# A change to a kernel

A Trainium2 kernel in Tile. Each change is traced through the code before it is run; then its result is given, and at the end why.

## The inputs

From the reference program:

~~~python
D_MODEL = 1024
BATCH = 1
SEQ = 256
DEPTH = 2
DEC_BATCH = 8
DEC_SEQ = 4
PAST_LEN = 1024
PAGE_SIZE = 128
HEAD_DIM = 64
MIX_WIDTH = D_MODEL
SGU_WIDTH = MIX_WIDTH // 4
SGU_GROUPS = 4
SGU_GROUP_DIM = SGU_WIDTH // SGU_GROUPS
ATT_WIDTH = MIX_WIDTH - SGU_WIDTH
N_ATT_HEADS = ATT_WIDTH // HEAD_DIM
DIL_PATTERNS = ((128, 1), (512, 4), (2048, 16))
HEADS_PER_PATTERN = N_ATT_HEADS // len(DIL_PATTERNS)
ROT_DIM = HEAD_DIM // 4
ROPE_THETA = 500000.0
CHUNK = 128
QBLOCK = 128
N_MEM = 256
MEM_HEADS = 4
MEM_HEAD_DIM = D_MODEL // MEM_HEADS
D_FF = 4 * D_MODEL
IN_COLS = 3 * ATT_WIDTH + 2 * SGU_WIDTH
DEEPNORM_ALPHA = (2 * DEPTH) ** 0.25
DEEPNORM_BETA = (8 * DEPTH) ** -0.25
LN_EPS = 1e-5
NEG = -1e30
kernel_name = 'hymba_style_dilated_attn_chunk_sgu_deepnorm_step'
_first_inputs = setup_inputs
_narrow_inputs = setup_inputs
~~~

The reference program's inputs, by name, type and shape:

~~~text
x_prompt: float32 [1, 256, 1024]
x_sample: float32 [8, 4, 1024]
cache_kv_w128: float32 [2, 8, 128, 2, 4, 64]
cache_kv_w512: float32 [2, 8, 512, 2, 4, 64]
cache_kv_w2048: float32 [2, 8, 1024, 2, 4, 64]
cache_mem_kv: float32 [2, 8, 256, 2, 4, 256]
mem_prompt: float32 [1, 256, 1024]
w_in: float32 [2, 1024, 2816]
sgu_ln_g: float32 [2, 256]
sgu_ln_b: float32 [2, 256]
w_spatial: float32 [2, 4, 128, 128]
b_spatial: float32 [2, 4, 128]
w_mix_out: float32 [2, 1024, 1024]
ln1_g: float32 [2, 1024]
ln1_b: float32 [2, 1024]
w_xq: float32 [2, 1024, 1024]
w_xkv: float32 [2, 1024, 2048]
w_xo: float32 [2, 1024, 1024]
ln2_g: float32 [2, 1024]
ln2_b: float32 [2, 1024]
w_up: float32 [2, 1024, 4096]
w_down: float32 [2, 4096, 1024]
ln3_g: float32 [2, 1024]
ln3_b: float32 [2, 1024]
~~~

## The kernel

This version passes the check below. Parts that the changes do not touch are left out, as marked.

~~~python
from contextlib import ExitStack
import numpy as np
import concourse.bass as bass
import concourse.tile as tile
from concourse import mybir
from concourse.bass_utils import run_bass_kernel_spmd
F32 = mybir.dt.float32
F32R = mybir.dt.float32r
AF = mybir.ActivationFunctionType
ALU = mybir.AluOpType
AX = mybir.AxisListType
D = 1024
SEQ = 256
NB = 8
NT = 4
NS = NB * NT
TOK = SEQ + NS
DEPTH = 2
PAST = 1024
KT = 8
ATT = 768
ALPHA = (2 * DEPTH) ** 0.25
EPS = 1e-5
NEG = -1e30
EXP_LN = "natural_log_exp_and_others"
GELU_C = float(np.sqrt(2.0 / np.pi))
C_ID, C_ONE, C_MQ, C_MD, C_BD, C_RC, C_RS, C_RP, C_END = 0, 128, 256, 1024, 1440, 1472, 1760, 2048, 2080
def constants():
    c = np.zeros((128, C_END), np.float32)
    c[:, C_ID:C_ID + 128] = np.eye(128)
    c[:, C_ONE:C_ONE + 128] = 1.0 / D
    dist = 128 + np.arange(128)[:, None] - np.arange(256)[None, :]
    for g, (win, dil) in enumerate(((128, 1), (512, 4), (2048, 16))):
        ok = (dist >= 0) & (dist <= win) & (dist % dil == 0)
        c[:, C_MQ + 256 * g:C_MQ + 256 * (g + 1)] = np.where(ok, 0.0, NEG)
    r = np.arange(128)
    t, b = r // 32, (r % 32) // 4
    c[:, C_MD:C_MD + 128] = np.where(np.arange(128)[None, :] >= t[:, None], 0.0, NEG)
    n = np.arange(32)
    nb, nt = n // 4, n % 4
    same = nb[None, :] == b[:, None]
    for g in range(3):
        seen = nt[None, :] <= t[:, None] if g == 0 else nt[None, :] == t[:, None]
        c[:, C_MD + 320 + 32 * g:C_MD + 352 + 32 * g] = np.where(same & seen, 0.0, NEG)
    c[:32, C_BD:C_BD + 32] = nb[:, None] == nb[None, :]
    pos = np.concatenate([np.arange(SEQ), PAST + np.tile(np.arange(NT), NB)]).astype(np.float32)
    inv = (500000.0 ** (-np.arange(8) / 8.0)).astype(np.float32)
    ang = (pos[:, None] * inv[None, :]).astype(np.float32).astype(np.float64)
    cos, sin = np.cos(ang).T, np.sin(ang).T
    c[:, C_RC:C_RC + TOK] = 1.0
    for h in (0, 64):
        c[h:h + 8, C_RC:C_RC + TOK] = cos
        c[h + 8:h + 16, C_RC:C_RC + TOK] = cos
        c[h:h + 8, C_RS:C_RS + TOK] = -sin
        c[h + 8:h + 16, C_RS:C_RS + TOK] = sin
    c[:, C_RP:C_RP + 32] = np.arange(128)[:, None] == nt[None, :]
    return c
class Null:
    def __getattr__(self, name):
        return self
    def __call__(self, *a, **k):
        return self
    def __getitem__(self, i):
        return self
    def __enter__(self):
        return self
    def __exit__(self, *a):
        return False
class Stream:
    def __init__(self, pool, nc, tag, shape, bufs, order, source, recording):
        self.pool, self.nc, self.tag, self.shape, self.bufs = pool, nc, tag, shape, bufs
        self.order, self.source, self.recording = order, source, recording
        self.issued, self.pos, self.tiles = 0, 0, {}
    def issue(self, n=1):
        if self.recording:
            return
        while n and self.issued < min(len(self.order), max(self.pos - 1, 0) + self.bufs):
            t = self.pool.tile(self.shape, F32, name=self.tag, tag=self.tag, bufs=self.bufs)
# ... lines 79 to 83 left out
    def request(self, key, ahead):
        i = self.pos
        self.pos += 1
        if self.recording:
            self.order.append(key)
            return self.pool.tile(self.shape, F32)
# ... lines 90 to 92 left out
class Tasks:
    def __init__(self):
        self.now = 0.0
        self.flags = {}
        self.bg = []
    def flag(self, name, latency=1200.0):
        self.flags[name] = self.now + latency
    def add(self, gen, prio=5, wait=None, delay=0.0):
        self.bg.append([prio, wait if wait else self.now + delay, gen])
        self.bg.sort(key=lambda e: e[0])
    def ready(self, e):
        return self.flags.get(e[1], 1e18) if isinstance(e[1], str) else e[1]
    def step(self, stall=False):
        todo = [e for e in self.bg if self.ready(e) <= self.now]
        if not todo:
            if not stall or not self.bg:
                return None
            todo = [min(self.bg, key=self.ready)]
            assert self.ready(todo[0]) < 1e17, "all tasks wait"
            self.now = self.ready(todo[0])
        e = todo[0]
# ... lines 114 to 123 left out
        return r[0]
    def run(self, main, rate, until=None):
        credit = 0.0
        for cost in main:
            credit = min(credit + cost * rate, 4000.0)
            while credit > 0:
                r = self.step()
                if r is None:
                    break
                credit -= r
            if until is not None and until in self.flags:
                break
    def drain(self):
        while self.bg:
            self.step(True)
def build(ctx, tc, I, O, worder, corder, recording):
    nc = tc.nc
    V, S, G, T = nc.vector, nc.scalar, nc.gpsimd, nc.tensor
    sb = ctx.enter_context(tc.tile_pool(name="sb", bufs=1))
    pp = ctx.enter_context(tc.tile_pool(name="pp", bufs=1, space=bass.MemoryType.PSUM))
    def slot(shape, dt=F32, name="slot"):
        return sb.tile(shape, dt, name=name, tag="slot", bufs=8)
    def etile(name="e", w=TOK):
        return sb.tile([128, w], F32, name=name, tag="e", bufs=6)
    def ptile(w, name="p3"):
        return sb.tile([128, w], F32, name=name, tag="p3", bufs=3)
    def small(w, name="sm"):
        return sb.tile([128, w], F32, name=name, tag="small", bufs=12)
    def lnt(name):
        return sb.tile([128, TOK], F32, name=name, tag="ln" + name)
    def stg(name="stg"):
        return sb.tile([128, 512], F32, name=name, tag="stg", bufs=2)
    def acc(name="acc"):
        return pp.tile([128, 512], F32, name=name, tag="acc", bufs=3)
    def tr(name="tr"):
        return pp.tile([128, 512], F32, name=name, tag="tr", bufs=3)
    def dec(name="dec"):
        return pp.tile([128, 512], F32, name=name, tag="dec", bufs=2)
    def wsrc(t, key):
        name, l, k0, c0 = key
        return [(t, I[name][l, k0:k0 + 1024, c0:c0 + 256].rearrange("(k p) n -> p k n", p=128))]
    def csrc(t, key):
        name, l, i, kv = key
        if name == "mem":
# ... lines 168 to 170 left out
        dst = t.rearrange("p (t c) -> p t c", t=4)
# ... lines 172 to 185 left out
        pos = 0
        done = 0
        parts = {}
    W = Weights()
    W.parts = {}
    def split_to(j):
        while W.done <= min(j, 2 * len(worder) - 1):
            k = W.done
            if k % 2 == 0:
                W.raw = ws.request(worder[k // 2], 1)
                cs.issue(1)
            raw = W.raw[:, :, 128 * (k % 2):128 * (k % 2) + 128]
            h = sb.tile([128, KT, 128], F32R, name="wh", tag="wh", bufs=3)
            lo = sb.tile([128, KT, 128], F32R, name="wl", tag="wl", bufs=3)
            S.activation(h, raw, AF.Copy)
            V.tensor_sub(lo, raw, h.bitcast(F32))
            W.parts[k] = (h, lo)
            W.done += 1
    def weights(n, key, look):
        i = W.pos
        W.pos += n
        if recording:
            for j in range(i, i + n):
                if j % 2 == 0:
                    worder.append(key)
            return [(nc, nc)] * n
        split_to(i + look)
        return [W.parts.pop(j) for j in range(i, i + n)]
    def mm3(ps, wt, H, L, k, first, last):
        wh, wl = wt
        T.matmul(ps, wh[:, k], H[:, k], start=first, stop=False)
        T.matmul(ps, wh[:, k], L[:, k], start=False, stop=False)
        T.matmul(ps, wl[:, k], H[:, k], start=False, stop=last)
    def linear(name, l, k0, tiles, H, L, N, evac, first_group=False):
        n = 0
        for i, c in enumerate(tiles):
            key = (name, l, k0, 256 * c)
            if i == 0 and first_group:
                pair = weights(2, key, 2)
                ps = [acc(), acc()]
                for k in range(KT):
                    for a in range(2):
                        mm3(ps[a][:, :N], pair[a], H, L, k, k == 0, k == KT - 1)
                tasks.now += 48 * (N * 0.4167 + 3)
                for a in range(2):
                    evac(2 * c + a, ps[a][:, :N])
                yield 48 * (N * 0.4167 + 3)
                continue
            for a in range(2):
                (wt,) = weights(1, key, 2)
                ps = acc()
                for k in range(KT):
                    mm3(ps[:, :N], wt, H, L, k, k == 0, k == KT - 1)
                tasks.now += 24 * (N * 0.4167 + 3)
                evac(2 * c + a, ps[:, :N])
                yield 24 * (N * 0.4167 + 3)
    const = sb.tile([128, C_END], F32, name="const")
    nc.sync.dma_start(out=const[:, 0:C_MQ], in_=I["const"][:, 0:C_MQ])
    ident = const[:, C_ID:C_ID + 128]
    ones = const[:, C_ONE:C_ONE + 128]
    mq = const[:, C_MQ:C_MQ + 768].rearrange("p (g k) -> p g k", g=3)
    md = const[:, C_MD:C_MD + 416]
# ... lines 248 to 258 left out
    lnr = sb.tile([96, 128], F32, name="lnr")
# ... lines 260 to 264 left out
    zq = sb.tile([128, 2304], F32, name="zq")
    zp = [sb.tile([128, 1184], F32, name=f"zp{i}") for i in range(2)]
    z2 = sb.tile([128, 640], F32, name="z2")
    zn = sb.tile([128, 2, 128], F32, name="zn")
# ... lines 269 to 272 left out
    V.memset(zn, 0.0)
    def diag(z, base, outer, n_outer, inner, n_inner, last=1):
        v = z[:, base:base + outer * n_outer] if base + outer * n_outer <= z.shape[1] else None
        assert v is not None
# ... lines 277 to 280 left out
    xres = sb.tile([128, KT, TOK], F32, name="xres")
    xH = slot([128, KT, TOK], F32R, name="xH")
    xL = slot([128, KT, TOK], F32R, name="xL")
    for n in range(KT):
        ps = tr()
# ... lines 286 to 290 left out
    tasks = Tasks()
    S.preload_act_table_set(EXP_LN)
    lnp = sb.tile([128, 96], F32, name="lnp")
    def norm_parameters():
        p0 = tr()
        T.transpose(p0[:, 0:96], lnr[0:96, :], ident[0:96, 0:96])
        S.copy(lnp, p0[:, 0:96])
        yield 110, 0
    def lncol(j, a, l, n):
        c = 32 * j + 16 * a + 8 * l + n
        return lnp[:, c:c + 1]
    def scaled_input():
        for n in range(KT):
            G.tensor_add(xres[:, n], xH[:, n].bitcast(F32), xL[:, n].bitcast(F32))
            G.tensor_scalar(xres[:, n], xres[:, n], ALPHA, None, op0=ALU.mult)
            yield 0, 2000
    tasks.add(scaled_input(), 6, delay=10000)
    tasks.add(norm_parameters(), 6, delay=30000)
    class LN:
        def __init__(self):
            self.s, self.q, self.c = lnt("s"), lnt("q"), lnt("c")
            self.done, self.centered = [], False
            self.sums = []
        def sums_of(self, n):
            e = etile("sq")
            S.activation(e, xres[:, n], AF.Square)
            if n == 7:
                self.e7 = e
                return
            self.sums.append((xres[:, n], e))
            if len(self.sums) == 2:
                (x0, e0), (x1, e1) = self.sums
                G.tensor_add(self.s, x0, x1)
                G.tensor_add(self.q, e0, e1)
            elif len(self.sums) > 2:
                G.tensor_add(self.s, self.s, xres[:, n])
                G.tensor_add(self.q, self.q, e)
        def add(self, n, ps):
            V.tensor_add(xres[:, n], xres[:, n], ps)
            if self.centered:
                self.shift()
                self.sums_of(n)
            else:
                self.done.append(n)
            if n == 1:
                G.tensor_add(self.s, xres[:, 0], xres[:, 1])
                tasks.add(self.center(), 0, delay=1500)
# ... lines 338 to 348 left out
        def shift(self):
            if self.next < KT:
                k = self.next
                G.tensor_sub(xres[:, k], xres[:, k], self.c)
                self.next += 1
        def finish(self, j, l, H, L, last=None, flag=None):
            pd, pq = tr(), tr()
            T.matmul(pd[:, :TOK], ones, self.s, start=True, stop=False)
            T.matmul(pq[:, :TOK], ones, self.q, start=True, stop=False)
            T.matmul(pd[:, :TOK], ones, xres[:, 7], start=False, stop=True)
            T.matmul(pq[:, :TOK], ones, self.e7, start=False, stop=True)
            self.pd, self.pq = pd[:, :TOK], pq[:, :TOK]
            yield from self.apply(j, l, H, L, last)
            if flag:
                tasks.flag(flag, 0.0)
        def apply(self, j, l, H, L, last=None):
            yield 2000, 0
            m2, rstd = self.c, self.q
            S.activation(m2, self.pd, AF.Square)
            S.activation(self.s, self.pd, AF.Copy)
            V.scalar_tensor_tensor(out=m2, in0=self.pq, scalar=EPS, in1=m2, op0=ALU.add, op1=ALU.subtract)
            S.activation(m2, m2, AF.Ln)
            S.activation(rstd, m2, AF.Exp, scale=-0.5)
            yield 0, 2500
            y = {}
            for i in range(KT + 2):
                if i < KT:
                    y[i] = etile("y")
                    if i in (0, 1, 4):
                        V.tensor_sub(y[i], xres[:, i], self.pd)
                    else:
                        G.tensor_sub(y[i], xres[:, i], self.s)
                n = i - 1
                if 0 <= n < KT:
                    V.scalar_tensor_tensor(out=y[n], in0=y[n], scalar=lncol(j, 0, l, n), in1=rstd,
                                           op0=ALU.mult, op1=ALU.mult)
                    dst = H if last is None else last
                    S.activation(dst[:, n], y[n], AF.Identity, bias=lncol(j, 1, l, n))
                n = i - 2
                if n >= 0 and last is None:
                    V.scalar_tensor_tensor(out=L[:, n], in0=y[n], scalar=lncol(j, 1, l, n),
                                           in1=H[:, n].bitcast(F32), op0=ALU.add, op1=ALU.subtract)
                    G.tensor_scalar(xres[:, n], y.pop(n), lncol(j, 1, l, n), ALPHA, op0=ALU.add, op1=ALU.mult)
                yield 0, 900
    def gelu2(dst, ps):
        e = etile("ge")
        S.activation(e, ps, AF.Square)
        V.tensor_scalar(e, e, 0.044715 * GELU_C, GELU_C, op0=ALU.mult, op1=ALU.add)
        V.tensor_mul(e, e, ps)
        S.activation(e, e, AF.Tanh)
        V.scalar_tensor_tensor(out=dst, in0=e, scalar=1.0, in1=ps, op0=ALU.add, op1=ALU.mult)
    SWAP = list(range(8, 16)) + list(range(8)) + list(range(16, 32))
    def rope(dst, ps):
        e, f = etile("ro"), etile("ro")
        V.stream_shuffle(out=f, in_=ps, mask=SWAP)
        V.tensor_mul(e, ps, rope_c)
        G.tensor_mul(f, f, rope_s)
        G.tensor_add(dst, e, f)
    P_OUT = ["kv_w128_prompt", "kv_w512_prompt", "kv_w2048_prompt"]
    S_OUT = ["kv_w128_sample", "kv_w512_sample", "kv_w2048_sample"]
    def layer(l, xH, xL):
        tasks.flags.clear()
        flag = tasks.flag
        qT = slot([128, 6, TOK], name="qT")
        kT = slot([128, 6, TOK], name="kT")
        vn = slot([128, 2304], name="vn")
        misc = slot([128, 2304], name="misc")
        vs = vn[0:32, 1536:2304]
        u2 = misc[:, 0:576].rearrange("p (a t) -> p a t", a=2)
        gg = misc[:, 576:1152].rearrange("p (a t) -> p a t", a=2)
        gn = misc[:, 1152:1920].rearrange("p (a t) -> p a t", a=3)
        sgb = sb.tile([128, 2, 256], F32, name="sgb")
# ... lines 421 to 424 left out
        bsp = sb.tile([128, 2, 128], F32, name="bsp")
# ... lines 426 to 428 left out
        wst = sb.tile([128, 4, 128], F32, name="wst")
        wbd = sb.tile([32, 4, 32], F32, name="wbd")
        def spatial_weights():
            wm = wsn.rearrange("p (g s) -> p g s", g=4)
            G.affine_select(out=wm, in_=wm, pattern=[[0, 4], [-1, 128]], compare_op=ALU.is_ge,
                            fill=0.0, base=0, channel_multiplier=1)
            ps = tr()
            for g in range(4):
                T.transpose(ps[:, 128 * g:128 * g + 128], wsn[:, 128 * g:128 * g + 128], ident)
            S.copy(wst.rearrange("p g t -> p (g t)"), ps)
            yield 450, 2500
            ps = tr()
            T.matmul(ps[0:32, 0:128], const[:, C_RP:C_RP + 32],
                     wst[:, :, None, 0:4].to_broadcast([128, 4, 8, 4]), start=True, stop=True)
            V.tensor_mul(wbd, ps[0:32, 0:128].rearrange("p (g t) -> p g t", g=4),
                         bd[:, None, :].to_broadcast([32, 4, 32]))
            yield 300, 0
        def evac_in(n, ps):
            if n >= 20:
                gelu2(gg[:, n - 20], ps)
                flag(f"gate{n - 20}")
                if n == 21:
                    S.preload_act_table_set(EXP_LN)
            elif n >= 18:
                gelu2(u2[:, n - 18], ps)
            elif n < 6:
                rope(qT[:, n], ps)
                flag(f"q{n}", 3500)
            elif n < 12:
                rope(kT[:, n - 6], ps)
                flag(f"k{n - 6}", 3500)
            else:
                g, a = divmod(n - 12, 2)
                vt[g, a] = etile("vt")
                S.copy(vt[g, a], ps)
                flag(f"v{n - 12}")
        vt = {}
        def natural(g, kv):
# ... lines 467 to 472 left out
            p4 = ps.rearrange("p (t c) -> p t c", t=2)
            if kv:
                dst = vn[:, 0:1536].rearrange("p (t c) -> p t c", t=2)[:, :, 256 * g:256 * g + 256]
            else:
                dst = stg().rearrange("p (t c) -> p t c", t=2)
            S.copy(dst, p4)
            o = O[P_OUT[g]]
            if g == 0:
                nc.sync.dma_start(out=o[l, 0, :, kv].rearrange("p h d -> p (h d)"), in_=dst[:, 1])
            else:
                nc.sync.dma_start(out=o[l, 0, :, kv].rearrange("(t p) h d -> p t (h d)", p=128), in_=dst)
            yield 450, 0
            ps = tr()
            for a in range(2):
                T.transpose(ps[0:32, 128 * a:128 * a + 128], src(a)[:, 256:288], ident)
            if kv:
                dst = vs[:, 256 * g:256 * g + 256]
            else:
                dst = sb.tile([32, 256], F32, name="ks", tag="ks", bufs=1)
            V.tensor_copy(dst, ps[0:32, 0:256])
            nc.sync.dma_start(out=O[S_OUT[g]][l, :, :, kv].rearrange("b t h d -> (b t) (h d)"), in_=dst)
            if kv:
                flag(f"vn{g}")
            yield 220, 0
        att = {}
        def gate_norm():
            yield "gate1"
            ps = tr()
            for tt in range(2):
                for a in range(2):
                    T.transpose(ps[:, 256 * tt + 128 * a:256 * tt + 128 * a + 128],
                                gg[:, a, 128 * tt:128 * tt + 128], ident)
            S.activation(gn[:, 0:2], ps.rearrange("p (t c) -> p t c", t=2), AF.Copy, scale=0.5)
            ps = tr()
            for a in range(2):
                T.transpose(ps[0:32, 128 * a:128 * a + 128], gg[:, a, 256:288], ident)
            S.activation(gn[0:32, 2], ps[0:32, 0:256], AF.Copy, scale=0.5)
            yield 700, 2000
            mv = small(6, "mv")
            for i in range(3):
                p = 128 if i < 2 else 32
                st = small(6, "st")
                V.bn_stats(out=st[0:p], in_=gn[0:p, i])
                V.bn_aggr(out=mv[0:p, 2 * i:2 * i + 2], in_=st[0:p])
                rs = small(2, "rs")
                V.tensor_scalar(rs[0:p, 0:1], mv[0:p, 2 * i + 1:2 * i + 2], EPS, None, op0=ALU.add)
                S.activation(rs[0:p, 0:1], rs[0:p, 0:1], AF.Ln)
                S.activation(rs[0:p, 1:2], rs[0:p, 0:1], AF.Exp, scale=-0.5)
                V.tensor_scalar(gn[0:p, i], gn[0:p, i], mv[0:p, 2 * i:2 * i + 1], rs[0:p, 1:2],
                                op0=ALU.subtract, op1=ALU.mult)
                G.tensor_mul(gn[0:p, i], gn[0:p, i], sgb[0:p, 0])
                G.tensor_add(gn[0:p, i], gn[0:p, i], sgb[0:p, 1])
                yield 0, 500
            nc.sync.dma_start(out=O["chunk_v_sample"][l].rearrange("b t c -> (b t) c"), in_=gn[0:32, 2])
            flag("gn", 3000)
        def sgu():
            H, L = att["H"], att["L"]
# ... lines 530 to 610 left out
        def unit_transpose(cu):
            kt = sb.tile([128, 8, 128], F32, name="kt", tag="kt", bufs=2)
# ... lines 613 to 622 left out
        def decode_scores():
# ... lines 624 to 626 left out
            def score(g, i, kt):
                if g == 0:
                    for b4 in range(4):
                        b = 4 * i + b4
                        for pr in range(2):
                            T.matmul(sc[:, 0:128], zq[:, 256 * b + 128 * pr:256 * b + 128 * pr + 128],
                                     kt[:, 2 * b4 + pr], start=(b == 0 and pr == 0), stop=False,
                                     skip_group_check=True)
                elif g == 1:
                    for pr in range(2):
                        for t in range(4):
                            c = 256 * i + 128 * pr + 32 * t
                            T.matmul(sc[32 * t:32 * t + 32, 128:256], zq[:, c:c + 32], kt[:, 2 * t + pr],
                                     start=False, stop=False, skip_group_check=True)
                else:
                    for b2 in range(2):
                        for pr in range(2):
                            for t in range(4):
                                c = 256 * (2 * i + b2) + 128 * pr + 32 * t
                                T.matmul(sc[32 * t:32 * t + 32, 256:320], zq[:, c:c + 32],
                                         kt[:, 2 * t + pr, 64 * b2:64 * b2 + 64],
                                         start=False, stop=False, skip_group_check=True)
# ... lines 649 to 688 left out
            s2 = sb.tile([128, 2, 64], F32, name="s2")
# ... lines 690 to 703 left out
            pn = sb.tile([32, 3, 128], F32, name="pn")
# ... lines 705 to 710 left out
        def decode_pv():
# ... lines 712 to 738 left out
            at = sb.tile([128, 6, 32], F32, name="at")
# ... lines 740 to 754 left out
            H, L = att["H"], att["L"]
            S.activation(H[:, 0:6, 256:288], at, AF.Copy)
            V.tensor_sub(L[:, 0:6, 256:288], at, H[:, 0:6, 256:288].bitcast(F32))
        def prompt_all():
            for p in range(2):
                for g in range(3):
                    yield f"k{2 * g + p}"
                    yield f"q{2 * g + p}"
                yield from prompt_scores(p)
# ... lines 764 to 768 left out
        tasks.add(prompt_all(), 3)
        tasks.add(gate_norm(), 4)
        tasks.add(spatial_weights(), 6, delay=25000)
        tasks.run(linear("w_in", l, 0, [3, 0, 4, 1, 5, 2, 9, 10, 6, 7, 8], xH, xL, TOK, evac_in, True), 1.5)
        att["H"] = slot([128, KT, TOK], F32R, name="attH")
        att["L"] = slot([128, KT, TOK], F32R, name="attL")
        flag("att", 0)
        tasks.add(sgu(), 6, "gn")
        tasks.add(prompt_pv(0), 3, "pt0")
        tasks.add(prompt_pv(1), 3, "pt1")
        tasks.drain()
        mem_nat = slot([128, 2, D], name="mem_nat")
        nc.sync.dma_start(out=mem_nat, in_=I["mem_prompt"][0].rearrange("(a p) d -> p a d", p=128))
        memH = slot([128, KT, 256], F32R, name="memH")
        memL = slot([128, KT, 256], F32R, name="memL")
        def mem_in():
            for n2 in range(4):
                ps = tr()
                for j in range(4):
                    n, a = 2 * n2 + j // 2, j % 2
                    T.transpose(ps[:, 128 * j:128 * j + 128], mem_nat[:, a, 128 * n:128 * n + 128], ident)
                p3 = ps.rearrange("p (n t) -> p n t", n=2)
                S.activation(memH[:, 2 * n2:2 * n2 + 2], p3, AF.Copy)
                V.tensor_sub(memL[:, 2 * n2:2 * n2 + 2], p3, memH[:, 2 * n2:2 * n2 + 2].bitcast(F32))
                yield 450, 0
        tasks.add(mem_in(), delay=12000)
        ln = LN()
        tasks.run(linear("w_mix_out", l, 0, range(4), att["H"], att["L"], TOK, ln.add), 0.3)
        xH = slot([128, KT, TOK], F32R, name="xH")
        xL = slot([128, KT, TOK], F32R, name="xL")
        tasks.add(ln.finish(0, l, xH, xL, flag="x1"), 0, delay=1200)
        kTm = slot([128, 8, 256], name="kTm")
        vm = slot([128, 2, D], name="vm")
        mt_out = O["mem_kv_prompt"][l, 0].rearrange("(t p) v h d -> p t v h d", p=128)
        def mem_natural(h, kv, src):
            ps = tr()
            for t in range(2):
                for a in range(2):
                    T.transpose(ps[:, 256 * t + 128 * a:256 * t + 128 * a + 128],
                                src[a][:, 128 * t:128 * t + 128], ident)
            p3 = ps.rearrange("p (t c) -> p t c", t=2)
            if kv:
                S.copy(vm[:, :, 256 * h:256 * h + 256], p3)
                if h == 3:
                    nc.sync.dma_start(out=mt_out[:, :, 1].rearrange("p t h d -> p t (h d)"), in_=vm)
            else:
                s = stg().rearrange("p (t c) -> p t c", t=2)
                S.copy(s, p3)
                nc.sync.dma_start(out=mt_out[:, :, 0, h], in_=s)
            if kv:
                flag(f"vm{h}")
            yield 450, 0
        vtm = {}
        def evac_kv(n, ps):
            if n < 8:
                S.copy(kTm[:, n], ps)
                if n % 2:
                    flag(f"km{n // 2}")
            else:
                vtm[n] = etile("vtm", 256)
                S.copy(vtm[n], ps)
                if n % 2:
                    tasks.add(mem_natural((n - 8) // 2, 1, [vtm.pop(n - 1), vtm.pop(n)]), 3, delay=1200)
        kv_main = linear("w_xkv", l, 0, range(8), memH, memL, 256, evac_kv)
        tasks.run(kv_main, 0.3, until="x1")
        qx = slot([128, KT, TOK], name="qx")
        def evac_q(n, ps):
            S.copy(qx[:, n], ps)
            flag(f"qx{n}")
        tasks.run(linear("w_xq", l, 0, range(4), xH, xL, TOK, evac_q), 0.3)
        ox = {"H": slot([128, KT, TOK], F32R, name="oxH"), "L": slot([128, KT, TOK], F32R, name="oxL")}
        def cross_prompt(h):
            yield f"km{h}"
# ... lines 842 to 876 left out
                V.tensor_sub(ox["L"][:, n, 0:256], o[:, 0:256], ox["H"][:, n, 0:256].bitcast(F32))
                yield 850, 0
        def cross_decode():
# ... lines 880 to 885 left out
            def score(b, mt, kt):
                for kd in range(2):
                    for h in range(4):
                        c = 128 * b + 32 * h
                        T.matmul(sc[32 * h:32 * h + 32, 128 * mt:128 * mt + 128], zp[kd][:, c:c + 32],
                                 kt[:, 2 * h + kd], start=(b == 0 and mt == 0 and kd == 0),
                                 stop=(b == 7 and kd == 1), skip_group_check=True)
            for b in range(8):
                for mt in range(2):
                    kt = unit_transpose(cs.request(("mem", l, 2 * b + mt, 0), 1))
                    cost = 900
                    if pend:
                        score(*pend.pop())
                        cost = 1450
                    pend.append((b, mt, kt))
                    yield cost, 700
            score(*pend.pop())
            p = ptile(256, "mp")
            m = small(4, "mm")
            V.reduce_max(m[:, 0:1], sc[:, 0:256], axis=AX.X)
            V.tensor_scalar(m[:, 0:1], m[:, 0:1], -0.0625, None, op0=ALU.mult)
            S.activation(p, sc[:, 0:256], AF.Exp, bias=m[:, 0:1], scale=0.0625, accum_out=m[:, 1:2])
            yield 500, 2000
            V.reciprocal(m[:, 2:3], m[:, 1:2])
# ... lines 910 to 934 left out
            H = ox["H"].rearrange("p (h k) t -> p h k t", k=2)[:, :, :, 256:288]
            L = ox["L"].rearrange("p (h k) t -> p h k t", k=2)[:, :, :, 256:288]
# ... lines 937 to 939 left out
        def lane(h0):
            yield from cross_prompt(h0)
            yield from cross_prompt(h0 + 2)
        tasks.add(cross_decode(), 1)
        tasks.add(lane(0), 2)
        tasks.add(lane(1), 2)
        tasks.run(kv_main, 2.0)
        tasks.drain()
        ln = LN()
        tasks.run(linear("w_xo", l, 0, range(4), ox["H"], ox["L"], TOK, ln.add), 0.3)
        xH = slot([128, KT, TOK], F32R, name="xH")
        xL = slot([128, KT, TOK], F32R, name="xL")
        tasks.add(ln.finish(1, l, xH, xL), 0, delay=1200)
        for h in range(4):
            tasks.add(mem_natural(h, 0, [kTm[:, 2 * h], kTm[:, 2 * h + 1]]))
        tasks.drain()
        hid = {}
        def up(j):
            H = slot([128, KT, TOK], F32R, name="hH")
            L = slot([128, KT, TOK], F32R, name="hL")
            hid[j] = (H, L)
            def evac(n, ps):
                n -= 8 * j
                r = etile("r")
                S.activation(r, ps, AF.Relu)
                S.activation(H[:, n], r, AF.Square)
                V.tensor_mul(r, r, r)
                V.tensor_sub(L[:, n], r, H[:, n].bitcast(F32))
            tasks.run(linear("w_up", l, 0, range(4 * j, 4 * j + 4), xH, xL, TOK, evac, j == 0), 0.3)
        def down(j):
            H, L = hid.pop(j)
            if j < 3:
                def evac(n, ps):
                    V.tensor_add(xres[:, n], xres[:, n], ps)
            else:
                evac = ln.add
            tasks.run(linear("w_down", l, 1024 * j, range(4), H, L, TOK, evac), 0.3)
        ln = LN()
        up(0)
        up(1)
        down(0)
        up(2)
        down(1)
        up(3)
        down(2)
        down(3)
        if l < DEPTH - 1:
            xH = slot([128, KT, TOK], F32R, name="xH")
            xL = slot([128, KT, TOK], F32R, name="xL")
            tasks.add(ln.finish(2, l, xH, xL), 0, delay=1200)
            tasks.drain()
            return xH, xL
        y = slot([128, KT, TOK], name="yT")
        tasks.add(ln.finish(2, l, None, None, y), 0, delay=1200)
        tasks.drain()
        for i in range(2):
            for tt in range(3):
                p, c = (128, 128 * tt) if tt < 2 else (32, 256)
                ps = tr()
                for j in range(4):
                    T.transpose(ps[0:p, 128 * j:128 * j + 128], y[:, 4 * i + j, c:c + p], ident)
                s = stg()
                (S.copy if tt % 2 else V.tensor_copy)(s[0:p], ps[0:p])
                if tt < 2:
                    dst = O["y_prompt"][0, 128 * tt:128 * tt + 128, 512 * i:512 * i + 512]
                else:
                    dst = O["y_sample"].rearrange("b t d -> (b t) d")[:, 512 * i:512 * i + 512]
                nc.sync.dma_start(out=dst, in_=s[0:p])
        return None, None
    for l in range(DEPTH):
        xH, xL = layer(l, xH, xL)
_INS = ["x_prompt", "x_sample", "cache_kv_w128", "cache_kv_w512", "cache_kv_w2048", "cache_mem_kv", "mem_prompt",
        "w_in", "sgu_ln_g", "sgu_ln_b", "w_spatial", "b_spatial", "w_mix_out", "ln1_g", "ln1_b",
        "w_xq", "w_xkv", "w_xo", "ln2_g", "ln2_b", "w_up", "w_down", "ln3_g", "ln3_b"]
_OUTS = [("y_prompt", (1, SEQ, D)), ("y_sample", (NB, NT, D)),
         ("kv_w128_prompt", (DEPTH, 1, 128, 2, 4, 64)), ("kv_w512_prompt", (DEPTH, 1, SEQ, 2, 4, 64)),
         ("kv_w2048_prompt", (DEPTH, 1, SEQ, 2, 4, 64)), ("mem_kv_prompt", (DEPTH, 1, 256, 2, 4, 256)),
         ("kv_w128_sample", (DEPTH, NB, NT, 2, 4, 64)), ("kv_w512_sample", (DEPTH, NB, NT, 2, 4, 64)),
         ("kv_w2048_sample", (DEPTH, NB, NT, 2, 4, 64)), ("chunk_v_sample", (DEPTH, NB, NT, 256))]
def kernel(**inputs):
# ... lines 1020 to 1023 left out
    I = {n: nc.dram_tensor(n, a.shape, mybir.dt.from_np(a.dtype), kind="ExternalInput").ap()
         for n, a in arrays.items()}
    O = {n: nc.dram_tensor("out_" + n, s, F32, kind="ExternalOutput").ap() for n, s in _OUTS}
    worder, corder = [], []
    none = Null()
    with ExitStack() as ctx:
        build(ctx, none, {n: none for n in I}, {n: none for n in O}, worder, corder, True)
    with tile.TileContext(nc) as tc, ExitStack() as ctx:
        build(ctx, tc, I, O, worder, corder, False)
    r = run_bass_kernel_spmd(nc, [arrays], core_ids=[0])
    return tuple(r.results[0]["out_" + n] for n, _ in _OUTS)
~~~

## The check

Each version is built for the chip and then run in the instruction-level simulator with its race detector on. The run must end, and the outputs must be finite and agree with the reference within bounds. A version can fail by a data race, a semaphore race, a deadlock, NaN or inf, wrong values, a read of memory that it has not written, or a refusal by the build. The simulator fills memory that was never written with NaN and refuses most reads of bytes that still belong to an earlier tile. Tile gives a tile its slot at its first write; tiles of one tag take their slots in the order in which the code first writes them, while other ready work may be reordered; a deadlock over slots is found when the kernel is built. The race detector takes semaphore waits and drains, with what follows from them, as order. Queue order serves between TensorE's matmuls and transposes, except in the row-tile case below; on another engine it does not order a compute instruction's write after an earlier compute instruction's read, whatever the distance. It also counts as data races, when nothing orders them, two engines on one PSUM bank and 32-partition quadrant, reads included; two matmuls from different row tiles of one tiling mode into one bank and quadrant; and two Pool instructions in which different Q7 cores both read or both write the same 16 partitions, the cores being counted from each operand's start partition. A wait on an engine's compute instruction covers its earlier compute instructions. Most reads of SBUF or PSUM bytes last written under another tensor's name are refused, padding included.

## Change 1, to the kernel above

~~~diff
--- before.py
+++ after.py
@@ -23,6 +23,8 @@
 EPS = 1e-5
 NEG = -1e30
 EXP_LN = "natural_log_exp_and_others"
+FOLDED = 2
+SPLIT_AHEAD = 300
 GELU_C = float(np.sqrt(2.0 / np.pi))
 C_ID, C_ONE, C_MQ, C_MD, C_BD, C_RC, C_RS, C_RP, C_END = 0, 128, 256, 1024, 1440, 1472, 1760, 2048, 2080
 def constants():
@@ -197,48 +199,42 @@
             raw = W.raw[:, :, 128 * (k % 2):128 * (k % 2) + 128]
             h = sb.tile([128, KT, 128], F32R, name="wh", tag="wh", bufs=3)
             lo = sb.tile([128, KT, 128], F32R, name="wl", tag="wl", bufs=3)
-            S.activation(h, raw, AF.Copy)
-            V.tensor_sub(lo, raw, h.bitcast(F32))
+            with tc.high_priority(offset=SPLIT_AHEAD):
+                S.activation(h, raw, AF.Copy)
+                V.tensor_sub(lo, raw, h.bitcast(F32))
             W.parts[k] = (h, lo)
             W.done += 1
-    def weights(n, key, look):
+    def weights(key):
         i = W.pos
-        W.pos += n
+        W.pos += 1
         if recording:
-            for j in range(i, i + n):
-                if j % 2 == 0:
-                    worder.append(key)
-            return [(nc, nc)] * n
-        split_to(i + look)
-        return [W.parts.pop(j) for j in range(i, i + n)]
+            if i % 2 == 0:
+                worder.append(key)
+            return nc, nc
+        split_to(i + 2)
+        return W.parts.pop(i)
     def mm3(ps, wt, H, L, k, first, last):
         wh, wl = wt
         T.matmul(ps, wh[:, k], H[:, k], start=first, stop=False)
         T.matmul(ps, wh[:, k], L[:, k], start=False, stop=False)
         T.matmul(ps, wl[:, k], H[:, k], start=False, stop=last)
-    def linear(name, l, k0, tiles, H, L, N, evac, first_group=False):
-        n = 0
+    def linear(name, l, k0, tiles, H, L, N, evac, norm=None, folded=0):
         for i, c in enumerate(tiles):
-            key = (name, l, k0, 256 * c)
-            if i == 0 and first_group:
-                pair = weights(2, key, 2)
-                ps = [acc(), acc()]
+            if i == 1 and folded:
+                for _ in norm.todo:
+                    pass
+            h, lo, cols = (norm.H, norm.L, TOK + 2) if i < folded else (H, L, N)
+            for a in range(2):
+                wt = weights((name, l, k0, 256 * c))
+                p = acc()
                 for k in range(KT):
-                    for a in range(2):
-                        mm3(ps[a][:, :N], pair[a], H, L, k, k == 0, k == KT - 1)
-                tasks.now += 48 * (N * 0.4167 + 3)
-                for a in range(2):
-                    evac(2 * c + a, ps[a][:, :N])
-                yield 48 * (N * 0.4167 + 3)
-                continue
-            for a in range(2):
-                (wt,) = weights(1, key, 2)
-                ps = acc()
-                for k in range(KT):
-                    mm3(ps[:, :N], wt, H, L, k, k == 0, k == KT - 1)
-                tasks.now += 24 * (N * 0.4167 + 3)
-                evac(2 * c + a, ps[:, :N])
-                yield 24 * (N * 0.4167 + 3)
+                    mm3(p[:, :cols], wt, h, lo, k, k == 0, k == KT - 1)
+                tasks.now += 24 * (cols * 0.4167 + 3)
+                if i < folded:
+                    evac(2 * c + a, *norm.fold(p))
+                else:
+                    evac(2 * c + a, p[:, :N], None)
+                yield 24 * (cols * 0.4167 + 3)
     const = sb.tile([128, C_END], F32, name="const")
     nc.sync.dma_start(out=const[:, 0:C_MQ], in_=I["const"][:, 0:C_MQ])
     ident = const[:, C_ID:C_ID + 128]
@@ -307,25 +303,47 @@
     tasks.add(scaled_input(), 6, delay=10000)
     tasks.add(norm_parameters(), 6, delay=30000)
     class LN:
-        def __init__(self):
+        def __init__(self, j, l, fold=True):
             self.s, self.q, self.c = lnt("s"), lnt("q"), lnt("c")
             self.done, self.centered = [], False
             self.sums = []
+            self.j, self.l = j, l
+            self.H = None
+            self.folds = fold
+        def fold_input(self, n):
+            if self.H is None:
+                self.H = slot([128, KT, TOK + 2], F32R, name="fH")
+                self.L = slot([128, KT, TOK + 2], F32R, name="fL")
+                gb = lnp[:, 32 * self.j:32 * self.j + 32].rearrange("p (a l n) -> p n a l", a=2, l=2)[:, :, :, self.l]
+                S.activation(self.H[:, :, TOK:], gb, AF.Copy)
+                V.tensor_sub(self.L[:, :, TOK:], gb, self.H[:, :, TOK:].bitcast(F32))
+            g = lncol(self.j, 0, self.l, n)
+            S.activation(self.H[:, n, :TOK], xres[:, n], AF.Copy, scale=g)
+            V.scalar_tensor_tensor(out=self.L[:, n, :TOK], in0=xres[:, n], scalar=g,
+                                   in1=self.H[:, n, :TOK].bitcast(F32), op0=ALU.mult, op1=ALU.subtract)
+        def fold(self, ps):
+            w = small(2, "fw")
+            V.tensor_copy(w, ps[:, TOK:TOK + 2])
+            e = etile("fy")
+            V.scalar_tensor_tensor(out=e, in0=self.s, scalar=w[:, 0:1], in1=ps[:, :TOK],
+                                   op0=ALU.mult, op1=ALU.subtract)
+            V.scalar_tensor_tensor(out=e, in0=e, scalar=-1.0, in1=self.q, op0=ALU.mult, op1=ALU.mult)
+            return e, w[:, 1:2]
         def sums_of(self, n):
+            if self.folds:
+                self.fold_input(n)
             e = etile("sq")
             S.activation(e, xres[:, n], AF.Square)
-            if n == 7:
-                self.e7 = e
-                return
             self.sums.append((xres[:, n], e))
             if len(self.sums) == 2:
                 (x0, e0), (x1, e1) = self.sums
                 G.tensor_add(self.s, x0, x1)
                 G.tensor_add(self.q, e0, e1)
             elif len(self.sums) > 2:
-                G.tensor_add(self.s, self.s, xres[:, n])
-                G.tensor_add(self.q, self.q, e)
-        def add(self, n, ps):
+                eng = V if n == 7 else G
+                eng.tensor_add(self.s, self.s, xres[:, n])
+                eng.tensor_add(self.q, self.q, e)
+        def add(self, n, ps, bias):
             V.tensor_add(xres[:, n], xres[:, n], ps)
             if self.centered:
                 self.shift()
@@ -351,44 +369,34 @@
                 k = self.next
                 G.tensor_sub(xres[:, k], xres[:, k], self.c)
                 self.next += 1
-        def finish(self, j, l, H, L, last=None, flag=None):
+        def stats(self):
             pd, pq = tr(), tr()
-            T.matmul(pd[:, :TOK], ones, self.s, start=True, stop=False)
-            T.matmul(pq[:, :TOK], ones, self.q, start=True, stop=False)
-            T.matmul(pd[:, :TOK], ones, xres[:, 7], start=False, stop=True)
-            T.matmul(pq[:, :TOK], ones, self.e7, start=False, stop=True)
-            self.pd, self.pq = pd[:, :TOK], pq[:, :TOK]
-            yield from self.apply(j, l, H, L, last)
-            if flag:
-                tasks.flag(flag, 0.0)
-        def apply(self, j, l, H, L, last=None):
-            yield 2000, 0
+            T.matmul(pd[:, :TOK], ones, self.s, start=True, stop=True)
+            T.matmul(pq[:, :TOK], ones, self.q, start=True, stop=True)
             m2, rstd = self.c, self.q
-            S.activation(m2, self.pd, AF.Square)
-            S.activation(self.s, self.pd, AF.Copy)
-            V.scalar_tensor_tensor(out=m2, in0=self.pq, scalar=EPS, in1=m2, op0=ALU.add, op1=ALU.subtract)
+            S.activation(self.s, pd[:, :TOK], AF.Copy)
+            S.activation(m2, pd[:, :TOK], AF.Square)
+            V.scalar_tensor_tensor(out=m2, in0=pq[:, :TOK], scalar=EPS, in1=m2, op0=ALU.add, op1=ALU.subtract)
             S.activation(m2, m2, AF.Ln)
             S.activation(rstd, m2, AF.Exp, scale=-0.5)
-            yield 0, 2500
-            y = {}
+        def apply(self, H, L=None, last=False):
+            j, l, y = self.j, self.l, {}
             for i in range(KT + 2):
                 if i < KT:
                     y[i] = etile("y")
-                    if i in (0, 1, 4):
-                        V.tensor_sub(y[i], xres[:, i], self.pd)
-                    else:
-                        G.tensor_sub(y[i], xres[:, i], self.s)
+                    (V if i in (0, 1, 4) else G).tensor_sub(y[i], xres[:, i], self.s)
                 n = i - 1
                 if 0 <= n < KT:
-                    V.scalar_tensor_tensor(out=y[n], in0=y[n], scalar=lncol(j, 0, l, n), in1=rstd,
+                    V.scalar_tensor_tensor(out=y[n], in0=y[n], scalar=lncol(j, 0, l, n), in1=self.q,
                                            op0=ALU.mult, op1=ALU.mult)
-                    dst = H if last is None else last
-                    S.activation(dst[:, n], y[n], AF.Identity, bias=lncol(j, 1, l, n))
+                    if H is not None:
+                        S.activation(H[:, n], y[n], AF.Identity, bias=lncol(j, 1, l, n))
                 n = i - 2
-                if n >= 0 and last is None:
-                    V.scalar_tensor_tensor(out=L[:, n], in0=y[n], scalar=lncol(j, 1, l, n),
-                                           in1=H[:, n].bitcast(F32), op0=ALU.add, op1=ALU.subtract)
-                    G.tensor_scalar(xres[:, n], y.pop(n), lncol(j, 1, l, n), ALPHA, op0=ALU.add, op1=ALU.mult)
+                if n >= 0 and not last:
+                    if L is not None:
+                        V.scalar_tensor_tensor(out=L[:, n], in0=y[n], scalar=lncol(j, 1, l, n),
+                                               in1=H[:, n].bitcast(F32), op0=ALU.add, op1=ALU.subtract)
+                    G.tensor_scalar(xres[:, n], y[n], lncol(j, 1, l, n), ALPHA, op0=ALU.add, op1=ALU.mult)
                 yield 0, 900
     def gelu2(dst, ps):
         e = etile("ge")
@@ -406,7 +414,7 @@
         G.tensor_add(dst, e, f)
     P_OUT = ["kv_w128_prompt", "kv_w512_prompt", "kv_w2048_prompt"]
     S_OUT = ["kv_w128_sample", "kv_w512_sample", "kv_w2048_sample"]
-    def layer(l, xH, xL):
+    def layer(l, xH, xL, norm):
         tasks.flags.clear()
         flag = tasks.flag
         qT = slot([128, 6, TOK], name="qT")
@@ -443,7 +451,9 @@
             V.tensor_mul(wbd, ps[0:32, 0:128].rearrange("p (g t) -> p g t", g=4),
                          bd[:, None, :].to_broadcast([32, 4, 32]))
             yield 300, 0
-        def evac_in(n, ps):
+        def evac_in(n, ps, bias):
+            if bias is not None:
+                V.tensor_scalar(ps, ps, bias, None, op0=ALU.add)
             if n >= 20:
                 gelu2(gg[:, n - 20], ps)
                 flag(f"gate{n - 20}")
@@ -478,9 +488,9 @@
             S.copy(dst, p4)
             o = O[P_OUT[g]]
             if g == 0:
-                nc.sync.dma_start(out=o[l, 0, :, kv].rearrange("p h d -> p (h d)"), in_=dst[:, 1])
+                nc.scalar.dma_start(out=o[l, 0, :, kv].rearrange("p h d -> p (h d)"), in_=dst[:, 1])
             else:
-                nc.sync.dma_start(out=o[l, 0, :, kv].rearrange("(t p) h d -> p t (h d)", p=128), in_=dst)
+                nc.scalar.dma_start(out=o[l, 0, :, kv].rearrange("(t p) h d -> p t (h d)", p=128), in_=dst)
             yield 450, 0
             ps = tr()
             for a in range(2):
@@ -489,8 +499,8 @@
                 dst = vs[:, 256 * g:256 * g + 256]
             else:
                 dst = sb.tile([32, 256], F32, name="ks", tag="ks", bufs=1)
-            V.tensor_copy(dst, ps[0:32, 0:256])
-            nc.sync.dma_start(out=O[S_OUT[g]][l, :, :, kv].rearrange("b t h d -> (b t) (h d)"), in_=dst)
+            S.copy(dst, ps[0:32, 0:256])
+            nc.scalar.dma_start(out=O[S_OUT[g]][l, :, :, kv].rearrange("b t h d -> (b t) (h d)"), in_=dst)
             if kv:
                 flag(f"vn{g}")
             yield 220, 0
@@ -523,7 +533,7 @@
                 G.tensor_mul(gn[0:p, i], gn[0:p, i], sgb[0:p, 0])
                 G.tensor_add(gn[0:p, i], gn[0:p, i], sgb[0:p, 1])
                 yield 0, 500
-            nc.sync.dma_start(out=O["chunk_v_sample"][l].rearrange("b t c -> (b t) c"), in_=gn[0:32, 2])
+            nc.scalar.dma_start(out=O["chunk_v_sample"][l].rearrange("b t c -> (b t) c"), in_=gn[0:32, 2])
             flag("gn", 3000)
         def sgu():
             H, L = att["H"], att["L"]
@@ -769,7 +779,8 @@
         tasks.add(prompt_all(), 3)
         tasks.add(gate_norm(), 4)
         tasks.add(spatial_weights(), 6, delay=25000)
-        tasks.run(linear("w_in", l, 0, [3, 0, 4, 1, 5, 2, 9, 10, 6, 7, 8], xH, xL, TOK, evac_in, True), 1.5)
+        tasks.run(linear("w_in", l, 0, [3, 0, 4, 1, 5, 2, 9, 10, 6, 7, 8], xH, xL, TOK, evac_in,
+                         norm, 0 if norm is None else FOLDED), 1.5)
         att["H"] = slot([128, KT, TOK], F32R, name="attH")
         att["L"] = slot([128, KT, TOK], F32R, name="attL")
         flag("att", 0)
@@ -792,11 +803,15 @@
                 V.tensor_sub(memL[:, 2 * n2:2 * n2 + 2], p3, memH[:, 2 * n2:2 * n2 + 2].bitcast(F32))
                 yield 450, 0
         tasks.add(mem_in(), delay=12000)
-        ln = LN()
+        ln = LN(0, l)
         tasks.run(linear("w_mix_out", l, 0, range(4), att["H"], att["L"], TOK, ln.add), 0.3)
-        xH = slot([128, KT, TOK], F32R, name="xH")
-        xL = slot([128, KT, TOK], F32R, name="xL")
-        tasks.add(ln.finish(0, l, xH, xL, flag="x1"), 0, delay=1200)
+        ln.stats()
+        qx = slot([128, KT, TOK], name="qx")
+        def evac_q(n, ps, bias):
+            S.activation(qx[:, n], ps, AF.Identity, bias=bias)
+            flag(f"qx{n}")
+        ln.todo = ln.apply(None)
+        tasks.run(linear("w_xq", l, 0, range(4), None, None, TOK, evac_q, norm=ln, folded=4), 0.3)
         kTm = slot([128, 8, 256], name="kTm")
         vm = slot([128, 2, D], name="vm")
         mt_out = O["mem_kv_prompt"][l, 0].rearrange("(t p) v h d -> p t v h d", p=128)
@@ -810,16 +825,16 @@
             if kv:
                 S.copy(vm[:, :, 256 * h:256 * h + 256], p3)
                 if h == 3:
-                    nc.sync.dma_start(out=mt_out[:, :, 1].rearrange("p t h d -> p t (h d)"), in_=vm)
+                    nc.scalar.dma_start(out=mt_out[:, :, 1].rearrange("p t h d -> p t (h d)"), in_=vm)
             else:
                 s = stg().rearrange("p (t c) -> p t c", t=2)
                 S.copy(s, p3)
-                nc.sync.dma_start(out=mt_out[:, :, 0, h], in_=s)
+                nc.scalar.dma_start(out=mt_out[:, :, 0, h], in_=s)
             if kv:
                 flag(f"vm{h}")
             yield 450, 0
         vtm = {}
-        def evac_kv(n, ps):
+        def evac_kv(n, ps, bias):
             if n < 8:
                 S.copy(kTm[:, n], ps)
                 if n % 2:
@@ -829,13 +844,6 @@
                 S.copy(vtm[n], ps)
                 if n % 2:
                     tasks.add(mem_natural((n - 8) // 2, 1, [vtm.pop(n - 1), vtm.pop(n)]), 3, delay=1200)
-        kv_main = linear("w_xkv", l, 0, range(8), memH, memL, 256, evac_kv)
-        tasks.run(kv_main, 0.3, until="x1")
-        qx = slot([128, KT, TOK], name="qx")
-        def evac_q(n, ps):
-            S.copy(qx[:, n], ps)
-            flag(f"qx{n}")
-        tasks.run(linear("w_xq", l, 0, range(4), xH, xL, TOK, evac_q), 0.3)
         ox = {"H": slot([128, KT, TOK], F32R, name="oxH"), "L": slot([128, KT, TOK], F32R, name="oxL")}
         def cross_prompt(h):
             yield f"km{h}"
@@ -898,7 +906,7 @@
                         score(*pend.pop())
                         cost = 1450
                     pend.append((b, mt, kt))
-                    yield cost, 700
+                    yield cost, 0
             score(*pend.pop())
             p = ptile(256, "mp")
             m = small(4, "mm")
@@ -943,54 +951,58 @@
         tasks.add(cross_decode(), 1)
         tasks.add(lane(0), 2)
         tasks.add(lane(1), 2)
-        tasks.run(kv_main, 2.0)
+        tasks.run(linear("w_xkv", l, 0, [0, 4, 1, 5, 2, 6, 3, 7], memH, memL, 256, evac_kv), 2.0)
         tasks.drain()
-        ln = LN()
+        ln = LN(1, l)
         tasks.run(linear("w_xo", l, 0, range(4), ox["H"], ox["L"], TOK, ln.add), 0.3)
+        ln.stats()
         xH = slot([128, KT, TOK], F32R, name="xH")
         xL = slot([128, KT, TOK], F32R, name="xL")
-        tasks.add(ln.finish(1, l, xH, xL), 0, delay=1200)
+        ln.todo = ln.apply(xH, xL)
         for h in range(4):
             tasks.add(mem_natural(h, 0, [kTm[:, 2 * h], kTm[:, 2 * h + 1]]))
-        tasks.drain()
         hid = {}
         def up(j):
             H = slot([128, KT, TOK], F32R, name="hH")
             L = slot([128, KT, TOK], F32R, name="hL")
             hid[j] = (H, L)
-            def evac(n, ps):
+            def evac(n, ps, bias):
                 n -= 8 * j
                 r = etile("r")
-                S.activation(r, ps, AF.Relu)
+                if bias is None:
+                    S.activation(r, ps, AF.Relu)
+                else:
+                    S.activation(r, ps, AF.Relu, bias=bias)
                 S.activation(H[:, n], r, AF.Square)
                 V.tensor_mul(r, r, r)
                 V.tensor_sub(L[:, n], r, H[:, n].bitcast(F32))
-            tasks.run(linear("w_up", l, 0, range(4 * j, 4 * j + 4), xH, xL, TOK, evac, j == 0), 0.3)
+            tasks.run(linear("w_up", l, 0, range(4 * j, 4 * j + 4), xH, xL, TOK, evac, norm=ln,
+                             folded=0 if j else FOLDED), 0.6)
         def down(j):
             H, L = hid.pop(j)
             if j < 3:
-                def evac(n, ps):
+                def evac(n, ps, bias):
                     V.tensor_add(xres[:, n], xres[:, n], ps)
             else:
                 evac = ln.add
             tasks.run(linear("w_down", l, 1024 * j, range(4), H, L, TOK, evac), 0.3)
-        ln = LN()
         up(0)
         up(1)
         down(0)
         up(2)
         down(1)
         up(3)
+        ln = LN(2, l, l < DEPTH - 1)
         down(2)
         down(3)
+        ln.stats()
         if l < DEPTH - 1:
             xH = slot([128, KT, TOK], F32R, name="xH")
             xL = slot([128, KT, TOK], F32R, name="xL")
-            tasks.add(ln.finish(2, l, xH, xL), 0, delay=1200)
-            tasks.drain()
-            return xH, xL
+            ln.todo = ln.apply(xH, xL)
+            return xH, xL, ln
         y = slot([128, KT, TOK], name="yT")
-        tasks.add(ln.finish(2, l, None, None, y), 0, delay=1200)
+        tasks.add(ln.apply(y, last=True), 0)
         tasks.drain()
         for i in range(2):
             for tt in range(3):
@@ -1004,10 +1016,11 @@
                     dst = O["y_prompt"][0, 128 * tt:128 * tt + 128, 512 * i:512 * i + 512]
                 else:
                     dst = O["y_sample"].rearrange("b t d -> (b t) d")[:, 512 * i:512 * i + 512]
-                nc.sync.dma_start(out=dst, in_=s[0:p])
-        return None, None
+                nc.scalar.dma_start(out=dst, in_=s[0:p])
+        return None, None, None
+    norm = None
     for l in range(DEPTH):
-        xH, xL = layer(l, xH, xL)
+        xH, xL, norm = layer(l, xH, xL, norm)
 _INS = ["x_prompt", "x_sample", "cache_kv_w128", "cache_kv_w512", "cache_kv_w2048", "cache_mem_kv", "mem_prompt",
         "w_in", "sgu_ln_g", "sgu_ln_b", "w_spatial", "b_spatial", "w_mix_out", "ln1_g", "ln1_b",
         "w_xq", "w_xkv", "w_xo", "ln2_g", "ln2_b", "w_up", "w_down", "ln3_g", "ln3_b"]
@@ -1028,7 +1041,7 @@
     none = Null()
     with ExitStack() as ctx:
         build(ctx, none, {n: none for n in I}, {n: none for n in O}, worder, corder, True)
-    with tile.TileContext(nc) as tc, ExitStack() as ctx:
+    with tile.TileContext(nc, schedule_with_timeline_sim=True) as tc, ExitStack() as ctx:
         build(ctx, tc, I, O, worder, corder, False)
     r = run_bass_kernel_spmd(nc, [arrays], core_ids=[0])
     return tuple(r.results[0]["out_" + n] for n, _ in _OUTS)
~~~

### Trace

1. The diff, hunk by hunk:
   - Constants `FOLDED = 2`, `SPLIT_AHEAD = 300`.
   - Weight splits (tags "wh", "wl", 3 slots each) are issued under `tc.high_priority`.
   - `weights` hands out one half-tile. `linear` loses the paired first group and gains `norm`/`folded`, with 290 columns.
   - `LN` gains `fold_input` (slots fH, fL, [128, 8, 290]), `fold` (tags "small", "e"), `stats` and a new `apply`. x7 now enters `self.s`, and its square enters `self.q`.
   - `layer` takes `norm`; `evac_in` takes a bias.
   - Several output DMAs move to `nc.scalar`; the ks/vs copies move to ScalarE.
   - `w_xq` moves ahead of `w_xkv`, and the `w_xkv` tiles are interleaved.
   - `stats()` is called straight in the code; `apply` is consumed inside `linear`. Two drains go.
   - The context gets `schedule_with_timeline_sim=True`.

2. Fold algebra. Operand rows are g·x for 288 columns, then g and b. The product is P = Wᵀ(g·x), with columns Wᵀg and Wᵀb. `in0=self.s, scalar=w[:, 0:1], in1=ps[:, :TOK]` with mult, subtract gives mean·Wᵀg − P. The next line multiplies by −1 and by `self.q` = rstd, giving (P − mean·Wᵀg)·rstd. The bias is Wᵀb. This equals the product of W with the normalised input. `evac_q` adds it by Identity, `evac` by Relu bias, `evac_in` by `tensor_scalar` on an SBUF tile.

3. Does `gb` pick the right columns? `lncol` is 32j+16a+8l+n. The 32 columns split as (a l n) with a=2, l=2, n=8, go to p n a l, and fixing l gives [128, 8, 2], the shape of `H[:, :, TOK:]`. For j=2, l=0, n=7, a=1 the column is 64+16+0+7=87, inside 96. `lnp` is written by `norm_parameters`, added before the first layer with delay 30000. The attention phase drains before the first `LN(0, l)`, so its writer precedes.

4. Operand legality. P is 290·4 = 1160 bytes, inside a 2048-byte bank. The first `scalar_tensor_tensor` has one tensor input in PSUM and one in SBUF; the Trainium skill allows VectorE at most one PSUM tensor input. The Copy activation with `scale=g` uses a per-partition [128,1] scale, which the skill lists as an ACTIVATE operand. No GpSimd line gained a PSUM operand: `apply` replaced reads of `self.pd` by `self.s` in SBUF, on VectorE.

5. Statistics. Could a sum be missing? `e7` is gone; every n reaches `sums`, the first two seed s and q, later ones add, and n=7 adds on VectorE. `stats` multiplies the complete sums with start and stop both True. `self.s` is overwritten by the mean after its matmul has read it, a WAR that Tile orders.
   Can `stats()` be issued before `center` ends? `center` is added at n=1 with priority 0 and delay 1500. Each later tile moves `now` by 24·(288·0.4167+3), about 2952, and gives about 886 credit at 0.3. Six tiles follow. Lines 338 to 348 are partly left out, so its yield count is unseen. The old `finish` issued its matmuls as soon as it first ran, 1200 later at the same priority, so little printed slack was removed. This stays a residual doubt, not a finding.

6. Slot counts for tag "slot", eight buffers:
   - `w_mix_out`: attH, attL, mem_nat, memH, memL, fH, fL make seven.
   - `w_xq`: memH, memL, fH, fL, qx make five, with att and mem_nat past their last use.
   - `w_xkv`: memH, memL, qx, kTm, vm, oxH, oxL make seven.
   - `w_xo`: kTm, oxH, oxL, fH, fL make five.
   - up(0): kTm, fH, fL, xH, xL, hH, hL make seven. up(1): fH and fL are dead and two more h tiles come; kTm, x pair, four h make seven.
   - down(3): h3 pair, fH, fL.
   - Layer 1 `w_in`: fH, fL, xH, xL, qT, kT make six while the folded tiles run; after them xH, xL, qT, kT, vn, misc and the two pt tiles make eight, and attH, attL come only after the `w_in` tiles have ended.

   Must any first write wait for a later one? In layer 1, kT is written at tile 3 from fH; xH and xL are written by `todo` at i=1; qT follows; none needs a slot whose last reader comes later. The counts close.

7. Single-slot "lns", "lnq", "lnc". `LN(1, l)` is built after all four folded `w_xq` tiles; `LN(2, ...)` after up(3), while `fold` reads the old s and q only in up(0); layer 1's `LN(0, 1)` after the folded `w_in`. Each overwrite follows the old readers in code.

8. xres. `todo` rewrites xres at i=1. For the first tile only norm.H and norm.L are read, already built from xres in `sums_of`. For `w_xq`, H is None, so no xH is needed; all four tiles use norm.H. For `w_up` and `w_in`, tiles 2 onward read xH, filled in full by the loop at i=1. up(1) and later use it with folded 0. The generator is consumed once each time.

9. Weights and priority. At half-tile i, parts through i+2 exist, three per tag. The split of i+2 takes the slot of i−1, whose matmuls were written earlier. Can high priority put an ACT split ahead of an evacuation on which it depends? Matmuls i−1 may need the "acc" bank of i−4, freed by an evacuation possibly on ACT. The split obtains its slot only through the release of i−1, which depends on those matmuls and through them on that evacuation, so the dependency chain puts the evacuation first. No cycle appears on the page.

10. Tag "e", six buffers. A folded rope evacuation uses fy and two ro, three; `apply` keeps about three y live. vtm pairs are handed to `mem_natural` after each odd n, which the interleaving keeps: c=4 gives n=8 and 9 together. The v half-tiles of `w_in` are not folded.

11. Removed waits. `x1` had one user, the old `run(..., until="x1")`. qx flags are now set before the lanes are added. memH must be issued before `w_xkv`: `mem_in` is ready 12000 after its addition, and two linears of about 23600 each go by. The prompt k-natural tasks run inside up; no new slot depends on their place. The recording build runs the same generators with Null, and keys are appended at even W.pos.

12. Space and DMA. The slot tag grows from 9216 to 9280 bytes, 512 in all; the total cannot be formed from the printed lines. The scalar-queue DMAs read the same tiles; Tile supplies their waits, and HWDGE covers ACT. The Trainium skill does not say anything of the timeline scheduling option.

13. Weighing. No step reached a fault. The riskiest new access is the read of s and q by `stats()` called directly; `center`'s priority 0 and the six remaining tiles close it as far as the page shows. Smaller risks are the 512 bytes of space and the changed scheduling option. The forecast is that the version passes.

Verdict before the run: it passes the check (chance of passing: 71 in 100).

### Result

The version passed the check.

## Why change 1 passed

A near version read memory that it had not written, or went out of bounds:

~~~text
RuntimeError: Attempt to read data for sbuf tensor xL_3993 (id: 437) accessed memory that's potentially conflicting with
  - oxL_2520 (line 146, 
~~~

From that version to this one (the hunks that bear on the fault; 11 others are left out):

~~~diff
--- before.py
+++ after.py
@@ -218,31 +219,21 @@
         T.matmul(ps, wh[:, k], L[:, k], start=False, stop=False)
         T.matmul(ps, wl[:, k], H[:, k], start=False, stop=last)
-    def linear(name, l, k0, tiles, H, L, N, evac, first_group=False, norm=None, folded=0):
+    def linear(name, l, k0, tiles, H, L, N, evac, norm=None, folded=0):
         for i, c in enumerate(tiles):
-            key = (name, l, k0, 256 * c)
+            if i == 1 and folded:
+                for _ in norm.todo:
+                    pass
             h, lo, cols = (norm.H, norm.L, TOK + 2) if i < folded else (H, L, N)
-            if i == 0 and first_group or i in (0, folded) and folded:
-                pair = weights(2, key, 2)
-                ps = [acc(), acc()]
+            for a in range(2):
+                wt = weights((name, l, k0, 256 * c))
+                p = acc()
                 for k in range(KT):
-                    for a in range(2):
-                        mm3(ps[a][:, :cols], pair[a], h, lo, k, k == 0, k == KT - 1)
-            else:
-                pair = None
-            for a in range(2):
-                if pair is None:
-                    (wt,) = weights(1, key, 2)
-                    p = acc()
-                    for k in range(KT):
-                        mm3(p[:, :cols], wt, h, lo, k, k == 0, k == KT - 1)
-                else:
-                    p = ps[a]
-                tasks.now += 24 * (N * 0.4167 + 3)
+                    mm3(p[:, :cols], wt, h, lo, k, k == 0, k == KT - 1)
+                tasks.now += 24 * (cols * 0.4167 + 3)
                 if i < folded:
                     evac(2 * c + a, *norm.fold(p))
                 else:
                     evac(2 * c + a, p[:, :N], None)
-                if pair is None or a:
-                    yield 24 * (N * 0.4167 + 3) * (2 if pair else 1)
+                yield 24 * (cols * 0.4167 + 3)
     const = sb.tile([128, C_END], F32, name="const")
     nc.sync.dma_start(out=const[:, 0:C_MQ], in_=I["const"][:, 0:C_MQ])
@@ -968,5 +959,5 @@
         xH = slot([128, KT, TOK], F32R, name="xH")
         xL = slot([128, KT, TOK], F32R, name="xL")
-        tasks.add(ln.apply(xH, xL), 0)
+        ln.todo = ln.apply(xH, xL)
         for h in range(4):
             tasks.add(mem_natural(h, 0, [kTm[:, 2 * h], kTm[:, 2 * h + 1]]))
@@ -1009,5 +1000,5 @@
             xH = slot([128, KT, TOK], F32R, name="xH")
             xL = slot([128, KT, TOK], F32R, name="xL")
-            tasks.add(ln.apply(xH, xL), 0)
+            ln.todo = ln.apply(xH, xL)
             return xH, xL, ln
         y = slot([128, KT, TOK], name="yT")
~~~

The place most easily broken is the order in the code between filling the layer's `xH`/`xL` and the first matmul that reads them. Tile itself orders a read after a write only if the write is already traced. A matmul traced before the write gets no edge, and the slot still holds an earlier tile.

In `up(0)` the first two tiles read `norm.H`/`norm.L`; from i = 2 they read `xH`/`xL`. The passing version runs `for _ in norm.todo: pass` at i = 1. All ten iterations of `apply`, so every `H[:, n]` and `L[:, n]` write, are traced before i = 2. The same line serves `w_in` in layer 1, through the returned `ln`.

The near version used `tasks.add(ln.apply(xH, xL), 0)`. That left `apply` to background steps, each yielding `0, 900`. Tile 0 yielded once and tile 1 twice before tile 2 read `xL`, so likely only a few of ten steps had been traced; `step` is partly left out.

The message names `xL_3993` on bytes of `oxL_2520`, likely the `xL` made after `w_xo`. The rule is the check's: most reads of bytes still under another tile's name are refused; the ordering comes from the code.

On a chip. No chip run of this version is shown, and a pass in the simulator leaves that open.

The trace in hindsight. The forecast was right. Step 8 decided it: `todo` fills `xH` and `xL` at i = 1, before the tiles from i = 2 read them, and `w_xq` needs neither. Step 13, though, ranked the read of s and q by `stats()` as riskiest; the near run points to the `xL` fill of step 8. The pass settles, for the simulator, the doubts about `stats()` and `center` in step 5, the 512 added bytes and the scheduling option in step 12, and the slot order in steps 6 and 9. Step 5 rested on `center`, none of whose body is printed: lines 338 to 348 are left out whole, not partly as that step says. Step 11 rested on the partly left-out `step` for when `mem_in` is issued.

To carry over. When a generator that fills a tile is moved between a background task list and the main code, find the first reader in code order and check that every fill is traced before it, since Tile cannot order a read after a write traced later.
